# A change to a kernel

A Trainium2 kernel in raw Bass. Each change is traced through the code before it is run; then its result is given, and at the end why.

## The inputs

From the reference program:

~~~python
D_MODEL = 1024
BATCH = 1
SEQ = 256
DEPTH = 2
EPS = 1e-6
ROPE_THETA = 10000.0
D_FF = 2816
CONV_K = 4
BLOCK = 128
D_MIX = 2 * D_MODEL
SSD_WIDTH = D_MIX // 2
SSD_HEAD_DIM = 64
SSD_HEADS = SSD_WIDTH // SSD_HEAD_DIM
SSD_GROUPS = 2
SSD_STATE = 128
SSD_CONV_DIM = SSD_WIDTH + 2 * SSD_GROUPS * SSD_STATE
SSD_CHUNK = 128
ML_WIDTH = D_MIX - SSD_WIDTH
ML_HEADS = 4
ML_V_DIM = ML_WIDTH // ML_HEADS
ML_QK_DIM = ML_V_DIM // 2
ML_CHUNK = 128
HY_SPLITS = (SSD_WIDTH, SSD_CONV_DIM, SSD_HEADS, ML_HEADS * ML_QK_DIM, ML_HEADS * ML_QK_DIM,
             ML_WIDTH, ML_WIDTH, ML_HEADS, ML_HEADS)
HY_IN = sum(HY_SPLITS)
ATT_HEAD_DIM = 64
ATT_HEADS = D_MODEL // ATT_HEAD_DIM
IDX_HEADS = ATT_HEADS // 2
IDX_DIM = ATT_HEAD_DIM
TOPK_MAX = 256
SA_SPLITS = (ATT_HEADS * ATT_HEAD_DIM, ATT_HEAD_DIM, ATT_HEAD_DIM, IDX_HEADS * IDX_DIM, IDX_DIM, IDX_HEADS)
SA_IN = sum(SA_SPLITS)
N_EVEN = (DEPTH + 1) // 2
N_ODD = DEPTH // 2
GRID_W = 64
NA_HEADS = 8
NA_HEAD_DIM = 64
def setup_inputs(seed=0):
    out = dict(first_inputs(seed))
    for name, value in second_inputs(seed + 1).items():
        if name != "x":
            out[name + "_2"] = value
    return out
def setup_inputs(seed=0):
    import zlib
    import numpy as np
    out = dict(_drawn_inputs(seed))
    spreads = {}
    factors = {'hy_conv_b': 2.89,
     'hy_d_skip': 3.611,
     'hy_igate_bias': 64.0,
     'hy_mlstm_norm': 3.438,
     'sa_q_norm': 8.0,
     'sa_k_norm': 8.0,
     'na_q_norm_2': 8.0,
     'na_k_norm_2': 8.0,
     'na_rpb_2': 5.971,
     'gla_gf_up_2': 2.669,
     'gla_gf_bias_2': 22.546,
     'gla_gb_bias_2': 43.04,
     'gla_out_norm_2': 3.886,
     'mla_cq_norm_2': 8.0,
     'mla_ckv_norm_2': 8.0,
     'mla_q_norm_2': 8.0,
     'mla_k_norm_2': 8.0,
     'ffn2_norm_2': 2.696,
     'gla_gb_up_2': 8.0}
    for name, (base, spread) in spreads.items():
        noise = np.random.default_rng([zlib.crc32(name.encode()), seed]).standard_normal(out[name].shape)
        drawn = base * np.exp(spread * noise) if base else spread * noise
        out[name] = __import__('jax').numpy.asarray(drawn.astype(out[name].dtype))
    for name, factor in factors.items():
        out[name] = (out[name] * factor).astype(out[name].dtype)
    return out
~~~

## The kernel

This version passes the check below. Parts that the changes do not touch are left out, as marked.

~~~python
from contextlib import ExitStack
import concourse.bass as bass
import numpy as np
from concourse import mybir
F32 = mybir.dt.float32
F32R = mybir.dt.float32r
BF16 = mybir.dt.bfloat16
I32 = mybir.dt.int32
ALU = mybir.AluOpType
ACT = mybir.ActivationFunctionType
AX = mybir.AxisListType
P = 128
S = 256
TT = S // P
D = 1024
KD = D // P
# ... lines 17 to 24 left out
COLS = 256
# ... lines 26 to 66 left out
WIDE = 512
Z_HALF = (Z_IN - Z_GL) // 2
Z_FIRST_KS = ((0, 3), (3, 6), (6, KD))
G_FFN, G_MIX, G_FFN1, G_MIX2, G_FFN2 = 0, 32, 48, 64, 80
G_CW, G_CB, G_SSD, G_ML, G_GLA, G_CQ, G_CKV = 96, 144, 156, 164, 172, 174, 178
G_MQ, G_MK, G_NQ, G_NK = 182, 184, 186, 188
N_GA, N_GB = 96, 94
# ... lines 74 to 104 left out
    for at, m in ((C_LE, i <= j), (C_GT, i > j), (C_GE, i >= j), (C_LT, i < j)):
# ... lines 106 to 116 left out
        self.at = {}
    def __call__(self, sem, n=1):
        self.at[sem.name] = self.at.get(sem.name, 0) + n
        return self.at[sem.name]
class Banks:
    def __init__(self):
        self.next, self.uses, self.filled = 0, [0] * 4, [0] * 4
    def take(self, by_piece=False):
        b = self.next
        self.next = (b + 1) % 4
# ... lines 127 to 129 left out
    def skip(self, n):
        self.next = (self.next + n) % 4
# ... lines 132 to 134 left out
        self.see, self.banks, self.piece = Tally(), Banks(), 0
    def link(self, ins):
        ins.then_inc(self.step, 1)
        self.e.wait_ge(self.step, self.see(self.step))
# ... lines 139 to 141 left out
def two_blocks(nc, A, out):
    with ExitStack() as ctx:
        def sb(name, shape, dt=F32, where=ctx):
            return where.enter_context(nc.sbuf_tensor(name, shape, dt))
        def sem(name):
            return ctx.enter_context(nc.semaphore(name))
        xT = sb("xT", [P, KD, S])
        hT = sb("hT", [P, 2, KD, S], F32R)
# ... lines 150 to 163 left out
        gain = sb("gain", [P, N_GA + N_GB])
# ... lines 165 to 172 left out
        squares = sb("squares", [P, 2048])
        sums = silu_gate[:, 1, 0:S]
# ... lines 175 to 180 left out
        down_rows = silu_gate[:, 1, :].rearrange("p (f s) -> p f s", f=2)
        square_rows = squares[:, :].rearrange("p (b f s) -> p b f s", b=4, f=2)
# ... lines 183 to 186 left out
        acc = ctx.enter_context(nc.psum_tensor("acc", [P, 4, 512], F32))
        bank = ctx.enter_context(nc.psum_tensor("bank", [P, 4, 512], F32))
# ... lines 189 to 233 left out
        with ExitStack() as m:
# ... lines 235 to 238 left out
            with ExitStack() as g:
# ... lines 240 to 264 left out
            mla_scale = sb("mla_scale", [P, TT * MLA_H], where=m)
            with ExitStack() as g:
                na_bias = sb("na_bias", [P, NA_H, TT, S], where=g)
            with ExitStack() as g:
# ... lines 269 to 274 stand in the diff
            lv = z[:, :, Z_CQ:Z_CQ + 512].rearrange("p a (h d) -> p a h d", h=MLA_H)
            qr, kr = (gt[:, n, 0:512].rearrange("p (a c) -> p a c", a=TT) for n in range(2))
            k_turned = gt[:, 0, 768:896].rearrange("p (a c) -> p a c", a=TT)
            k_squares = mix[:, 0, :]
# ... lines 279 to 285 left out
            am = squares[:, 0:512].rearrange("p (d a n) -> p d a n", d=2, a=TT)
            glT = mix[0:16, 1, 0:512].rearrange("p (d s) -> p d s", d=2)
            gl_rows = mix[0:17, 1, 0:512].rearrange("p (d s) -> p d s", d=2)
            gqT, gkT = (squares[:, n:n + 512].rearrange("p (j s) -> p j s", j=2) for n in (1024, 1536))
            a_in = squares[:, 1024:2048].rearrange("p (h a n) -> p h a n", h=GLA_H, a=TT)
# ... lines 291 to 295 left out
        piece_done = sem("piece_done")
# ... lines 297 to 325 left out
        down_low, down_added, first_full, first_ready = (
            sem("down_low_rows"), sem("down_added"), sem("last_pair_first_full"), sem("last_pair_first_ready"))
        x_flipped, last_full, out_ready = sem("x_flipped"), sem("last_rows_full"), sem("out_rows_ready")
        acc_full, acc_taken = sem("acc_full"), sem("acc_taken")
        x_ready, hT_hi, hT_ready = sem("x_ready"), sem("hT_hi"), sem("hT_ready")
        x_squares, sums_ready, sums_full = sem("x_squares"), sem("sums_ready"), sem("sums_full")
        totals_taken, gains_full, gains_taken = sem("totals_taken"), sem("gains_full"), sem("gains_taken")
# ... lines 333 to 338 stand in the diff
            sem("hy_gate_in"), sem("hy_gate_log"), sem("hy_decay_in"), sem("hy_decay_exp"))
        hy_bc, hy_xs, hy_xde, hy_weighed, hy_diag = (
            sem("hy_bc_made"), sem("hy_xs_made"), sem("hy_xde_made"), sem("hy_weighed"), sem("hy_diag_made"))
        hy_gated, hy_squares, hy_roots, hy_y = sem("hy_gated"), sem("hy_squares"), sem("hy_roots"), sem("hy_y_made")
# ... lines 343 to 360 left out
        def halves(b, w=COLS):
            return bank[:, b, :].rearrange("p (a c) -> p a c", a=2)[:, :, 0:w]
# ... lines 363 to 381 left out
        def load(t, src):
            n = t.piece
            t.piece += 1
            t.e.wait_ge(piece_done, n + 1)
            k = src.shape[1]
            dst = raw[:, n % SLOTS, 0:k * src.shape[2]].rearrange("p (k c) -> p k c", k=k)
            t.e.dma_start(dst, src).then_inc(raw_in[n % SLOTS], 16)
        def cols_of(w, c, n=COLS):
            return w.rearrange("(k p) c -> p k c", p=P)[:, :, bass.ds(c, n)]
        def rows_of(w, r, n=D):
            return w.rearrange("(k p) c -> p k c", p=P)[:, bass.ds(r, 2), 0:n]
        def load_cols(t, w, c, n=COLS):
            load(t, cols_of(w, c, n))
        def load_rows(t, w, r, n=D):
            load(t, rows_of(w, r, n))
# ... lines 397 to 401 left out
        def split_lo(t, n):
            if n < len(PIECES):
                size = PIECES[n]
                t.e.wait_ge(hi_ready, n + 1)
                t.e.tensor_tensor(part_lo[:, n % SLOTS, 0:size], raw[:, n % SLOTS, 0:size],
                                  part_hi[:, n % SLOTS, 0:size].bitcast(F32), ALU.subtract).then_inc(lo_ready, 1)
        def next_hi(t):
            t.piece += 1
            split_hi(t, t.piece - 1 + LEAD)
        def next_lo(t):
            t.piece += 1
            split_lo(t, t.piece - 1 + LEAD)
        def through(t):
            return SLOTS + t.piece
        def arrived(t):
            n = t.piece
            t.piece += 1
            t.e.wait_ge(lo_ready, n + 1)
            return n % SLOTS
# ... lines 421 to 423 left out
        def slot_cols(s, part, w=COLS):
            return parts[part][:, s, 0:KD * w].rearrange("p (k c) -> p k c", k=KD)
        def slot_rows(s, part, n=D):
            return parts[part][:, s, 0:2 * n].rearrange("p (k c) -> p k c", k=2)
        PASSES = ((0, 0), (0, 1), (1, 0))
        def opening_half(v, g):
            return v[:, 0, g * KD * COLS // 2:(g + 1) * KD * COLS // 2]
        def load_opening(t, w):
            for g, landed in ((0, first_raw), (1, raw_in[0])):
# ... lines 433 to 436 left out
                t.e.dma_start(opening_half(raw, g).rearrange("p (k c) -> p k c", k=KD // 2),
                              cols_of(w, 0)[:, g * KD // 2:(g + 1) * KD // 2, :]).then_inc(landed, 16)
# ... lines 439 to 442 left out
        def split_lo_opening(t, g):
            t.e.wait_ge(hi_ready if g else first_hi, 1)
            t.e.tensor_tensor(opening_half(part_lo, g), opening_half(raw, g), opening_half(part_hi, g).bitcast(F32),
                              ALU.subtract).then_inc(lo_ready if g else first_lo, 1)
        def ffn_sync(t, wg, wu, wd, last=False):
# ... lines 448 to 468 left out
        def high_of(banks):
            return banks[:, :, 0:S]
        def low_of(banks):
            return banks[:, :, S:2 * S]
        def down_banks(b):
            return (acc, bank, bank, acc)[b][:, (0, 0, 2, 2)[b]:(2, 2, 4, 4)[b], :]
        def ffn_up(t, c, s, which, between=None, narrow_first=None):
# ... lines 476 to 479 left out
            def wide(first):
                for f in range(2):
                    for k in range(KD):
                        mm = pe.matmul(tiles[:, f, :].rearrange("p (h s) -> p h s", h=2),
                                       slot_cols(s, 0)[:, k, f * P:(f + 1) * P], hT[:, :, k, :], start=(first and k == 0),
                                       stop=(not first and k == KD - 1), skip_group_check=True)
                return mm
            def narrow(first):
                for f in range(2):
                    for k in range(KD):
                        mm = pe.matmul(tiles[:, f, 0:S], slot_cols(s, 1)[:, k, f * P:(f + 1) * P], hT[:, 0, k, :],
                                       start=(first and k == 0), stop=(not first and k == KD - 1), skip_group_check=True)
                return mm
# ... lines 493 to 502 left out
        def ffn_up_first(t, s, hi_k, both_k):
            pe = t.e
            def narrow(f, ks):
                for k in ks:
                    if f == 0:
                        hi_k(k)
                    pe.matmul(up_banks(0, 0)[:, f, 0:S], slot_cols(s, 1)[:, k, f * P:(f + 1) * P], hT[:, 0, k, :],
                              start=(k == 0), stop=False, skip_group_check=True)
# ... lines 511 to 527 left out
        def ffn_up_opening(t, hi_k, both_k):
            pe = t.e
            for g in range(2):
                ks = range(g * KD // 2, (g + 1) * KD // 2)
# ... lines 532 to 548 left out
        def down_tile(pe, rows_hl, moving, d, first, last, passes=PASSES):
            for g, w in passes:
                mm = pe.matmul(acc[:, d // 2, (d % 2) * S:(d % 2 + 1) * S], rows_hl(w)[:, d * P:(d + 1) * P], moving(g),
                               start=(first and d % 2 == 0 and g + w == 0), stop=(last and g == 1),
                               skip_group_check=True)
            return mm
        def ffn_down(t, b, s, k0, k1, split_end):
# ... lines 556 to 558 left out
            def wide(f, first):
                for k in range(k0, k1):
                    mm = pe.matmul(tiles[:, f, :].rearrange("p (h s) -> p h s", h=2),
                                   slot_cols(s, 0)[:, k - k0, f * P:(f + 1) * P], ff[:, :, k, :], start=(first and k == 0),
                                   stop=(not first and k == FF_K - 1), skip_group_check=True)
                return mm
            def narrow(f, first):
                for k in range(k0, k1):
                    mm = pe.matmul(tiles[:, f, 0:S], slot_cols(s, 1)[:, k - k0, f * P:(f + 1) * P], ff[:, 0, k, :],
                                   start=(first and k == 0), stop=(not first and k == FF_K - 1), skip_group_check=True)
                return mm
            if split_end:
                wide(0, True)
                narrow(0, False).then_inc(first_full, 1)
# ... lines 573 to 585 left out
        def ffn_tensor(t, k):
# ... lines 587 to 590 left out
            else:
                ffn_up_first(t, arrived(t), *hT_waits(t))
# ... lines 593 to 598 left out
            for c in range(1, CHUNKS):
                for which in range(2):
                    if k == 0 and c == 1 and which == 0:
                        pe.wait_ge(acc_taken, 4 * t.acc_uses)
# ... lines 603 to 605 left out
                    if c == 1 and which == 0:
                        pe.wait_ge(acc_taken, 4 * t.acc_uses)
# ... lines 608 to 631 left out
        def last_down_tensor(t, done):
            pe = t.e
            def product(a, h, s, k0, k1, c, w, apart=False):
                out = bank[:, 0, 0:w] if apart else acc[:, 2 * h + a, c:c + w]
                for g, part in PASSES:
                    for k in range(k0, k1):
                        mm = pe.matmul(out, ff[:, g, k, a * P:(a + 1) * P],
                                       parts[part][:, s, (k - k0) * WIDE + c:(k - k0) * WIDE + c + w],
                                       start=(k == (k0 if apart else 0) and g + part == 0), stop=(k == FF_K - 1 and g == 1),
                                       skip_group_check=True)
                return mm
            for h in range(2):
                pe.wait_ge(up_out if h else gate_out, done + CHUNKS - 1)
                for j, (k0, k1) in enumerate(LAST_KS):
# ... lines 646 to 648 left out
                    if h and k1 == FF_K:
                        product(0, h, s, k0, k1, 0, WIDE).then_inc(last_full, 1)
# ... lines 651 to 668 left out
        def ffn_scalar(t, k):
            act = t.e
            p = t.piece
            for c in range(CHUNKS):
# ... lines 673 to 677 left out
                else:
                    act.wait_ge(sums_ready, 3 * (k // 2) + 2 * (k % 2) + 1)
                act.activation(low_rows[:, 0, :, :], low_of(up_banks(c, 0)), ACT.Copy).then_inc(gate_low, 1)
# ... lines 681 to 688 left out
                act.activation(low_rows[:, 1, :, :], low_of(up_banks(c, 1)), ACT.Copy).then_inc(up_low, 1)
# ... lines 690 to 704 left out
        def ffn_down_scalar(t, at):
            act = t.e
            def high(k):
                act.activation(hT[:, 0, k, :], xT[:, k, :], ACT.Copy, scale=gain[:, at + k:at + k + 1]).then_inc(hT_hi, 1)
            def low_out(f0, f1):
                act.activation(down_rows[:, f0:f1, :], low_of(down_banks(b))[:, f0:f1, :], ACT.Copy).then_inc(down_low, 1)
            for b in range(4):
                next_hi(t)
                next_hi(t)
                if b < 3:
# ... lines 715 to 717 left out
                    act.wait_ge(x_ready, t.see(x_ready))
                    high(2 * b)
                    high(2 * b + 1)
                else:
                    act.wait_ge(first_ready, t.see(first_ready))
                    high(2 * b)
                    act.wait_ge(x_ready, t.see(x_ready))
                    high(2 * b + 1)
                act.activation(square_rows[:, b, :, :], xT[:, 2 * b:2 * b + 2, :], ACT.Square).then_inc(x_squares, 1)
# ... lines 727 to 761 left out
        def ffn_vector(t, k):
            dve = t.e
            p = t.piece
            for c in range(CHUNKS):
# ... lines 766 to 769 left out
                dve.tensor_tensor(v, high_of(up_banks(c, 0)), low_rows[:, 0, :, :], ALU.add).then_inc(gate_out, 1)
# ... lines 771 to 783 left out
                dve.tensor_tensor(up_rows, high_of(up_banks(c, 1)), low_rows[:, 1, :, :], ALU.add).then_inc(up_out, 1)
# ... lines 785 to 807 left out
        def ffn_down_vector(t, at):
            dve = t.e
            def added(k0, k1, sig):
                v, f0, f1 = xT[:, k0:k1, :], k0 % 2, k0 % 2 + k1 - k0
                dve.wait_ge(down_low, t.see(down_low))
                dve.scalar_tensor_tensor(v, high_of(down_banks(b))[:, f0:f1, :], 0.5, v, ALU.mult, ALU.add)\
                    .then_inc(down_added, 1)
                dve.wait_ge(down_added, t.see(down_added))
                dve.scalar_tensor_tensor(v, down_rows[:, f0:f1, :], 0.5, v, ALU.mult, ALU.add).then_inc(sig, 1)
                dve.wait_ge(sig, t.see(sig))
            def both_added(f, sig):
                v = xT[:, 2 * b + f, :]
                dve.scalar_tensor_tensor(v, low_of(down_banks(b))[:, f, :], 0.5, v, ALU.mult, ALU.add).then_inc(down_added, 1)
                dve.wait_ge(down_added, t.see(down_added))
                dve.scalar_tensor_tensor(v, high_of(down_banks(b))[:, f, :], 0.5, v, ALU.mult, ALU.add).then_inc(sig, 1)
                dve.wait_ge(sig, t.see(sig))
            def low(k):
                dve.wait_ge(hT_hi, t.see(hT_hi))
                dve.scalar_tensor_tensor(hT[:, 1, k, :], xT[:, k, :], gain[:, at + k:at + k + 1],
                                         hT[:, 0, k, :].bitcast(F32), ALU.mult, ALU.subtract).then_inc(hT_ready, 1)
# ... lines 828 to 893 left out
        def pre_scalar(t, at):
            act = t.e
            for b in range(4):
                act.wait_ge(x_ready, t.see(x_ready))
                for k in (2 * b, 2 * b + 1):
                    act.activation(hT[:, 0, k, :], xT[:, k, :], ACT.Copy, scale=gain[:, at + k:at + k + 1])\
                        .then_inc(hT_hi, 1)
            act.activation(squares[:, :], xT[:, :, :].rearrange("p k s -> p (k s)"), ACT.Square).then_inc(x_squares, 1)
            if t.piece:
                next_hi(t)
# ... lines 904 to 925 left out
        def pre_vector(t, at, scale):
            dve = t.e
            def add(b):
                add_vector(t, b, scale)
            def low(b):
                dve.wait_ge(hT_hi, t.see(hT_hi, 2))
                for k in (2 * b, 2 * b + 1):
                    dve.scalar_tensor_tensor(hT[:, 1, k, :], xT[:, k, :], gain[:, at + k:at + k + 1],
                                             hT[:, 0, k, :].bitcast(F32), ALU.mult, ALU.subtract).then_inc(hT_ready, 1)
            add(0)
            for b in range(1, 4):
                add(b)
                low(b - 1)
            low(3)
            next_lo(t)
            sums_vector(t)
            next_lo(t)
# ... lines 943 to 1020 left out
        def flip_out(t, dst, n, scale, rows_out, mine):
            for k0 in range(0, n, 2):
# ... lines 1023 to 1026 left out
                ks = range(k0, min(k0 + 2, n))
# ... lines 1028 to 1039 left out
        def flip_scalar(t, dst, n, scale=None, rows_out=P):
# ... lines 1041 to 1051 left out
        def flip_vector(t, dst, n, scale=None, rows_out=P):
# ... lines 1053 to 1056 left out
        def split_flip_scalar(t, dst, n, scale=None):
# ... lines 1058 to 1065 left out
        def split_flip_vector(t, dst, n, scale=None, signal=True):
# ... lines 1067 to 1117 left out
        def slot_part(s, part, k, w):
            return parts[part][:, s, 0:k * w].rearrange("p (k c) -> p k c", k=k)
# ... lines 1120 to 1160 left out
        def project_rows_vector(t, dsts, scale=1.0):
# ... lines 1162 to 1182 left out
        def down_scalar(t, n, to_x=False):
            for _ in range(n // 2 - (1 if to_x else 0)):
                next_hi(t)
        def down_vector(t, n):
            for _ in range(n // 2 - 2):
                next_lo(t)
# ... lines 1189 to 1213 left out
        def out_piece(t, actT, k0, first=False, last=False, halfway=None):
# ... lines 1215 to 1225 left out
        def hybrid_tensor(t):
# ... lines 1227 to 1302 left out
            def spread(n, h):
# ... lines 1304 to 1307 left out
                pe.matmul(bank_of(b).rearrange("p (k n) -> p k n", k=4), hy_ident[:, :], masks, start=False, stop=True,
                          skip_group_check=True).then_inc(full[b], 1)
# ... lines 1310 to 1591 left out
        def hybrid_vector(t):
# ... lines 1593 to 1621 left out
            first = []
# ... lines 1623 to 1654 left out
            for c in range(TT):
                cc = slice(c * P, (c + 1) * P)
                last = c * P + P - 1
# ... lines 1658 to 1798 left out
            d0 = hden[:, 0, :].rearrange("p (c h) -> p c h", c=TT)
# ... lines 1800 to 1870 left out
        def out_rows_tail(t):
# ... lines 1872 to 1874 left out
            for d, k in order:
# ... lines 1876 to 1878 left out
                if k == 7 and d in (1, 3, 5):
                    mm.then_inc(acc_full, 1)
            mm.then_inc(piece_done, 1)
        def sparse_tensor(t):
# ... lines 1883 to 1902 left out
            pe.wait_ge(acc_taken, 4 * t.acc_uses)
# ... lines 1904 to 1996 left out
        def head_views(ap, at, heads, d=64):
# ... lines 1998 to 2004 left out
        def flip_scaled_scalar(t, dst, n, scale=1.0):
# ... lines 2006 to 2012 left out
        def sparse_scalar(t):
# ... lines 2014 to 2041 left out
            act.activation(squares[:, 1024:1024 + TT * 64].rearrange("p (a d) -> p a d", a=TT), sa[:, :, SA_K:SA_K + 64],
                           ACT.Square).then_inc(squares_ready, 1)
            diagonals(0)
            first = out_of(3)
# ... lines 2046 to 2048 left out
            act.wait_ge(*first)
# ... lines 2050 to 2087 left out
            last = out_of(6)
# ... lines 2089 to 2095 left out
            for j in range(1, SA_H // 2 + 2):
# ... lines 2097 to 2104 left out
                if j == 1:
                    act.wait_ge(*last)
# ... lines 2107 to 2110 left out
                if j > 1:
                    act.wait_ge(sa_value, j - 1)
                    act.activation(hT[:, 0, j - 2, :], bank[:, value_bank, 0:S], ACT.Copy).then_inc(sa_out_hi, 1)
# ... lines 2114 to 2121 left out
        def sparse_vector(t):
# ... lines 2123 to 2160 left out
            dve.sem_inc(flip_src, 2)
# ... lines 2162 to 2175 left out
            dve.sem_inc(flip_src, 1)
            first = head_views(sa, 0, 8)
# ... lines 2178 to 2189 left out
            dve.sem_inc(flip_src, 2)
# ... lines 2191 to 2194 left out
            dve.sem_inc(norm_src, 1)
# ... lines 2196 to 2246 left out
            for j in range(SA_H // 2 + 2):
# ... lines 2248 to 2255 left out
                if j > 1:
                    dve.wait_ge(sa_out_hi, j - 1)
                    dve.tensor_tensor(hT[:, 1, j - 2, :], bank[:, value_bank, 0:S], hT[:, 0, j - 2, :].bitcast(F32),
                                      ALU.subtract).then_inc(sa_out_lo, 1)
# ... lines 2260 to 2272 left out
        def triple_sync(t, l):
            w = A["w_in_2"][l]
            def load_gates(n):
                for i in range(2):
                    load_pair(t, w, Z_GT + n * D + i * WIDE)
            for k0, k1 in Z_FIRST_KS:
                load(t, cols_of(w, Z_GL, 2 * Z_HALF)[:, k0:k1, :])
            load_pair(t, w, Z_NQ)
            load_rows(t, A["mla_w_uq_2"][l], 0, MLA_H * MLA_QK)
            load_rows(t, A["mla_w_ukv_2"][l], 0)
# ... lines 2283 to 2285 left out
            for r in (0, 2):
                load_rows(t, A["w_br_na_2"][l], r)
            load_gates(1)
            for r in (0, 2):
                load_rows(t, A["w_br_gla_2"][l], r)
# ... lines 2291 to 2298 stand in the diff
            return taken[b], t.banks.uses[b]
        def flip_banks(t, src, n, rows_out=P, order=None):
            pe, made = t.e, []
            for k0 in range(0, n, 2):
# ... lines 2303 to 2310 left out
        def gate_scalar(t, n, pair):
            if n in (2, 4):
                t.e.wait_ge(gt_free, t.see(gt_free))
            c = n % 2 * WIDE
            pair_scalar(t, pair, gt[:, :, c:c + WIDE], t.piece + 1, ACT.Tanh, root_half)
        def branch_tensor(t, k0, second_half=None):
# ... lines 2317 to 2319 left out
            s = arrived(t)
            for a in range(TT):
                if a and second_half:
                    second_half()
                for k in (k0, k0 + 1):
                    for g, w in PASSES:
# ... lines 2326 to 2329 left out
                if k0 and a == 0:
                    mm.then_inc(acc_full, 1)
            mm.then_inc(piece_done, 1)
        def branch_halves_tensor(t, k0):
# ... lines 2334 to 2337 left out
            for n in range(2):
# ... lines 2339 to 2344 left out
                if k0 and n == 0:
                    mm.then_inc(acc_full, 1)
            mm.then_inc(piece_done, 1)
        def combine(t, n, parts=(0, 1)):
            dve = t.e
            for a in parts:
                if a == 0:
                    dve.wait_ge(acc_full, t.see(acc_full))
                else:
                    dve.wait_ge(piece_done, through(t))
# ... lines 2355 to 2360 left out
            dve.sem_inc(acc_taken, 4)
            t.see(acc_taken, 4)
            dve.sem_inc(gt_free, 1)
        def combine_half(t, n):
            dve = t.e
            if n == 0:
                dve.wait_ge(acc_full, t.see(acc_full))
            else:
                dve.wait_ge(piece_done, through(t))
# ... lines 2370 to 2373 left out
            dve.sem_inc(acc_taken, 2)
# ... lines 2375 to 2381 left out
        def na_tensor(t, l, pair):
            pe = t.e
            base, pairs = NA_H * l, NA_H // 2 * l
            last = None
            lo = lambda h: 64 * (h % 2)
            def fill(i):
# ... lines 2388 to 2410 left out
                if i == 9:
                    last = arrived(t)
                if i >= 9:
                    pair_tensor(t, pair, 1, last, (i - 9,))
            for i in range(NA_H + 3):
# ... lines 2416 to 2426 left out
                if i >= 4 and i % 2 == 0:
# ... lines 2428 to 2431 left out
                    for st in range(TT):
                        for h in (h0, h0 + 1):
                            r = lo(h)
                            mm = pe.matmul(acc[r:r + 64, 3, 0:S], z[:, st, Z_NV + h * 64:Z_NV + (h + 1) * 64],
                                           soft_pT[:, h % 2, st * S:(st + 1) * S], start=(st == 0), stop=(st == TT - 1),
                                           skip_group_check=True)
# ... lines 2438 to 2558 left out
        def grow(t):
# ... lines 2560 to 2571 left out
            dve.sem_inc(gla_qk, 1)
# ... lines 2573 to 2649 left out
        def gla_vector(t, l):
# ... lines 2651 to 2653 left out
            for d in range(2):
# ... lines 2655 to 2671 left out
                dve.sem_inc(taken[of_half[1 - c % 2]], 1)
# ... lines 2673 to 2679 left out
            dve.sem_inc(gla_state, 1)
# ... lines 2681 to 2845 left out
        def triple_tensor(t, l):
# ... lines 2847 to 2850 left out
            first = [claim(t, by_piece=(j == 3)) for j in range(4)]
# ... lines 2852 to 2873 left out
            pe.wait_ge(acc_taken, 4 * t.acc_uses)
# ... lines 2875 to 2908 left out
            t.banks.skip(2)
# ... lines 2910 to 2915 left out
            t.banks.skip(2)
# ... lines 2917 to 2926 left out
            def flip_mix(half):
                pe.wait_ge(mix_ready, t.see(mix_ready))
                for k0 in (4 * half, 4 * half + 2):
                    b = claim(t)
                    for k in (k0, k0 + 1):
                        for a in range(TT):
                            mm = pe.transpose(bank[:, b, (k - k0) * S + a * P:(k - k0) * S + (a + 1) * P],
# ... lines 2934 to 2970 stand in the diff
            next_hi(t)
            next_hi(t)
            act.wait_ge(root_col_ready, t.see(root_col_ready))
            for j, b in enumerate(first):
# ... lines 2975 to 2981 left out
            for b in first:
                act.wait_ge(*evicted(t, b))
            for i in range(2):
                for a in range(TT):
                    o = 2 * i + a
                    ins = act.activation(squares[:, o * 256:(o + 1) * 256], z[:, a, Z_CQ + i * 256:Z_CQ + (i + 1) * 256],
                                         ACT.Square, accum_out=stat[:, 0, 24 + o:25 + o])
# ... lines 2989 to 2997 left out
            pair_scalar(t, pair, z[:, :, Z_NQ:Z_NQ + WIDE], t.piece)
# ... lines 2999 to 3001 left out
            for i, n in enumerate((3, 4)):
                for c in range(n):
                    if c == n - 1:
                        b = t.banks.take(by_piece=True)
                        next_hi(t)
                        act.wait_ge(piece_done, through(t))
# ... lines 3008 to 3037 left out
            pair_scalar(t, pair, z[:, :, Z_GR:Z_GR + WIDE], t.piece)
            pair = take_pair(t)
            next_hi(t)
            flip_out(t, lqT, 4, gain[:, G_MQ + l:G_MQ + l + 1], P, 0)
            t.piece += 1
            pair_scalar(t, pair, z[:, :, Z_NV:Z_NV + WIDE], t.piece)
            t.banks.skip(2)
            flip_out(t, lkT, 4, gain[:, G_MK + l:G_MK + l + 1], P, 0)
# ... lines 3046 to 3053 left out
            pair_scalar(t, pair, z[:, :, Z_GQ:Z_GQ + WIDE], t.piece)
            t.banks.skip(2)
            flip_out(t, na_qT, 4, gain[:, G_NQ + l:G_NQ + l + 1], P, 0)
            flip_out(t, na_kT, 4, gain[:, G_NK + l:G_NK + l + 1], P, 0)
            split_hi(t, t.piece - 1 + LEAD)
            pair = take_pair(t)
            next_hi(t)
# ... lines 3061 to 3072 stand in the diff
        def triple_vector(t, l):
            dve = t.e
            t.link(dve.memset(gl_rows, 1.0))
            root_col_vector(t, acc[:, 0, :])
# ... lines 3077 to 3085 left out
            dve.sem_inc(c_roots, 1)
# ... lines 3087 to 3113 left out
            dve.sem_inc(norm_src, 1)
# ... lines 3115 to 3151 left out
            flip_out(t, lqT, 4, gain[:, G_MQ + l:G_MQ + l + 1], P, 1)
            t.banks.skip(2)
            next_lo(t)
            flip_out(t, lkT, 4, gain[:, G_MK + l:G_MK + l + 1], P, 1)
            take_pair(t)
            norm_heads(Z_NK, k_made, wanted=True)
            dve.sem_inc(na_src, 1)
            t.banks.take()
            b = filled(t)
            dve.tensor_copy(lkrT[:, :, :], halves(b)).then_inc(taken[b], 1)
            next_lo(t)
            t.banks.skip(2)
            flip_out(t, na_qT, 4, gain[:, G_NQ + l:G_NQ + l + 1], P, 1)
            flip_out(t, na_kT, 4, gain[:, G_NK + l:G_NK + l + 1], P, 1)
            next_lo(t)
            dve.wait_ge(gl_log, t.see(gl_log))
            for d in range(2):
                ins = dve.scalar_tensor_tensor(gg[:, d, :, :], g_raw[:, d, :, :], 0.0, ge[:, d, :, :], ALU.min,
                                               ALU.subtract)
            ins.then_inc(gl_decays, 1)
            take_pair(t)
            next_lo(t)
            dve.wait_ge(bias_ready, l + 1)
            na_vector(t, l)
            gla_vector(t, l)
# ... lines 3177 to 3191 stand in the diff
            FFNS.append((A["ffn1_w1_2"][l], A["ffn1_w3_2"][l], A["ffn1_w2_2"][l], G_FFN1 + 8 * l))
            FFNS.append((A["ffn2_w1_2"][l], A["ffn2_w3_2"][l], A["ffn2_w2_2"][l], G_FFN2 + 8 * l))
        MIXERS = [(G_MIX, hybrid_sync, hybrid_tensor, hybrid_scalar, hybrid_vector, ()),
                  (G_MIX + 8, sparse_sync, sparse_tensor, sparse_scalar, sparse_vector, ())]
# ... lines 3196 to 3210 left out
        def setup_vector(t):
# ... lines 3212 to 3214 left out
            dve.tensor_tensor(w_gates_s[:, 1, :, :], w_gates[:, :, :], w_gates_s[:, 0, :, :].bitcast(F32), ALU.subtract)
# ... lines 3216 to 3235 left out
            dve.sem_inc(to_act, 1)
# ... lines 3237 to 3253 left out
        at = 0
# ... lines 3255 to 3259 left out
        at = 0
# ... lines 3261 to 3289 left out
        def _(act):
# ... lines 3291 to 3294 left out
            act.activation(gain[:, 0:N_GF], bank[:, b, 0:N_GF], ACT.Copy).then_inc(taken[b], 1)
            act.wait_ge(taken[b], t.banks.uses[b])
            for b in range(4):
                act.wait_ge(acc_full, b + 1)
                for k in (2 * b, 2 * b + 1):
                    act.activation(hT[:, 0, k, :], acc_pair(b)[:, k % 2, :], ACT.Copy, scale=gain[:, k:k + 1])\
                        .then_inc(hT_hi, 1)
                if b % 2:
                    split_hi_opening(t, b // 2)
            act.wait_ge(hT_ready, KD // 2)
            act.activation(squares[:, 0:1024], acc[:, 0:2, :].rearrange("p b n -> p (b n)"), ACT.Square).then_inc(x_first_squares, 1)
            split_hi(t, 1)
            act.wait_ge(hT_ready, KD)
            act.activation(squares[:, 1024:2048], acc[:, 2:4, :].rearrange("p b n -> p (b n)"), ACT.Square).then_inc(x_squares, 1)
            act.activation(xT[:, 4:8, :].rearrange("p k s -> p (k s)"), acc[:, 2:4, :].rearrange("p b n -> p (b n)"), ACT.Copy)\
                .then_inc(x_late, 1)
            t.see(x_ready, 4)
            split_hi(t, 2)
            for n in range(4):
# ... lines 3314 to 3320 stand in the diff
            last_down_scalar(t)
        @block.gpsimd
        def _(pool):
            t = Thread(pool, steps["pool"])
# ... lines 3325 to 3348 left out
            turned = [sa_rt[:, n * 512:(n + 1) * 512].rearrange("p (a h c) -> p a h c", a=TT, h=8) for n in range(4)]
# ... lines 3350 to 3361 left out
            for l in range(DEPTH):
# ... lines 3363 to 3381 left out
                pool.sem_inc(bias_ready, 1)
        @block.vector
        def _(dve):
# ... lines 3385 to 3394 left out
            def low_part(k):
                if k % 2 == 0:
                    dve.wait_ge(hT_hi, t.see(hT_hi, 2))
                dve.scalar_tensor_tensor(hT[:, 1, k, :], acc_pair(k // 2)[:, k % 2, :], gain[:, k:k + 1],
                                         hT[:, 0, k, :].bitcast(F32), ALU.mult, ALU.subtract).then_inc(hT_ready, 1)
# ... lines 3400 to 3408 left out
            dve.sem_inc(x_ready, 2)
            dve.sem_inc(acc_taken, 2)
            for counted in (acc_full, acc_taken, x_ready):
# ... lines 3412 to 3414 left out
            for n in range(4):
                ffn_vector(t, 2 * n)
                if n == 0:
                    dve.wait_ge(to_dve, t.see(to_dve))
                ffn_down_vector(t, MIXERS[n][0])
# ... lines 3420 to 3426 stand in the diff
            last_down_vector(t)
        @block.tensor
        def _(pe):
            t = Thread(pe, steps["pe"])
            t.acc_uses = t.roots = 0
            pe.sem_inc(piece_done, SLOTS)
# ... lines 3433 to 3439 left out
            for c in range(4):
# ... lines 3441 to 3451 left out
                mm.then_inc(acc_full, 1)
# ... lines 3453 to 3481 left out
~~~

## The check

Each version is built for the chip and then run in the instruction-level simulator with its race detector on. The run must end, and the outputs must be finite and agree with the reference within bounds. A version can fail by a data race, a semaphore race, a deadlock, NaN or inf, wrong values, a read of memory that it has not written, or a refusal by the build. The simulator fills memory that was never written with NaN and refuses most reads of bytes that still belong to an earlier tile.

## Change 1, to the kernel above

~~~diff
--- before.py
+++ after.py
@@ -269,6 +269,8 @@
                 ep = sb("ep", [P, 2, 2, S], where=g)
                 em = sb("em", [P, 2, 2, S], where=g)
                 go = sb("go", [P, TT, GLA_H, P], where=g)
+            with ExitStack() as g:
+                mixT = sb("mixT", [P, 2, KD, S], F32R, where=g)
             brT = branch[:, :, :, :]
             lq = soft[:, :, :, :].rearrange("p n a s -> p (n a s)").rearrange("p (a c) -> p a c", a=TT)
             lk = soft_pT[:, :, :].rearrange("p a (h d) -> p a h d", h=MLA_H)
@@ -333,6 +335,7 @@
         root_col_ready, root_row_full, root_row_ready = sem("root_col_ready"), sem("root_row_full"), sem("root_row_ready")
         gate_scaled, gate_out, up_out = sem("gate_scaled"), sem("gate_out"), sem("up_out")
         mix_ready, mix_hi = sem("mix_ready"), sem("mix_hi")
+        mix_pair_full = sem("mix_out_second_pair_full")
         hy_split = sem("hy_rows_split")
         hy_rows_in, hy_tap, hy_conv = sem("hy_rows_in"), sem("hy_tap_made"), sem("hy_conv_made")
         hy_gate_in, hy_gate_log, hy_decay_in, hy_decay_exp = (
@@ -2291,8 +2294,11 @@
             load_gates(2)
             for r in (0, 2):
                 load_rows(t, A["w_br_mla_2"][l], r)
-            for r in range(0, 8, 2):
-                load_rows(t, A["w_out_2"][l], r)
+            w = A["w_out_2"][l]
+            load(t, cols_of(w, COLS, WIDE)[:, 0:4, :])
+            load_cols(t, w, 0)
+            load(t, cols_of(w, COLS, WIDE)[:, 4:8, :])
+            load_cols(t, w, COLS + WIDE)
         def later_loaded(l):
             return 16 * (SA_LATER + LAYER_LATER * (l + 1))
         def evicted(t, b):
@@ -2934,37 +2940,72 @@
                                               mix[:, a, k * P:(k + 1) * P], ident)
                     mm.then_inc(full[b], 1)
                     banks.append(evicted(t, b))
-            def out_tile(s, d, k, passes=PASSES):
-                return down_tile(pe, lambda w: slot_rows(s, w)[:, k % 2, :], lambda g: hT[:, g, k, :], d, k == 0,
-                                 k == KD - 1, passes)
+            def out_bank(d):
+                return bank[:, d, :] if d < 2 else acc[:, d - 2, :] if d < 6 else bank[:, d - 4, :]
+            def wide(d, weights, ks, first=False, last=False):
+                for k in ks:
+                    mm = pe.matmul(out_bank(d).rearrange("p (h s) -> p h s", h=2), weights(0, d, k), mixT[:, :, k, :],
+                                   start=(first and k == ks[0]), stop=(last and k == ks[-1]), skip_group_check=True)
+                return mm
+            def narrow(d, weights, ks, first=False, last=False):
+                for k in ks:
+                    mm = pe.matmul(out_bank(d)[:, 0:S], weights(1, d, k), mixT[:, 0, k, :],
+                                   start=(first and k == ks[0]), stop=(last and k == ks[-1]), skip_group_check=True)
+                return mm
+            def half_rows(s, k0):
+                return lambda part, d, k: slot_part(s, part, 4, WIDE)[:, k - k0, (d - 2) * P:(d - 1) * P]
+            def all_rows(s, d0):
+                return lambda part, d, k: slot_cols(s, part)[:, k, (d - d0) * P:(d - d0 + 1) * P]
+            turned = t.banks.next
+            t.banks.skip(-turned % 4)
             flip_mix(0)
-            s = arrived(t)
+            w = half_rows(arrived(t), 0)
             pe.wait_ge(acc_taken, 4 * t.acc_uses - 2)
-            pe.wait_ge(mix_hi, 4 * l + 1)
-            for d in range(4):
-                for k in (0, 1):
-                    out_tile(s, d, k, ((0, 0), (0, 1)))
-            pe.wait_ge(*banks[0])
-            for d in range(4):
-                for k in (0, 1):
-                    out_tile(s, d, k, ((1, 0),))
+            for i in range(2):
+                pe.wait_ge(mix_hi, 4 * l + i + 1)
+                for d in (2, 3):
+                    narrow(d, w, (2 * i, 2 * i + 1), first=(i == 0))
+            for i in range(2):
+                pe.wait_ge(*banks[i])
+                for d in (2, 3):
+                    wide(d, w, (2 * i, 2 * i + 1))
             pe.wait_ge(acc_taken, 4 * t.acc_uses)
             t.acc_uses += 1
-            for d in range(4, KD):
-                for k in (0, 1):
-                    mm = out_tile(s, d, k)
+            for d in (4, 5):
+                wide(d, w, range(0, 4), first=True)
+            for d in (4, 5):
+                mm = narrow(d, w, range(0, 4))
             mm.then_inc(piece_done, 1)
             flip_mix(1)
-            for k0 in range(2, KD, 2):
-                s = arrived(t)
-                for d in range(KD):
-                    for k in (k0, k0 + 1):
-                        if d == 0:
-                            pe.wait_ge(*banks[k // 2])
-                        mm = out_tile(s, d, k)
-                    if k0 == KD - 2 and d in (1, 3, 5):
-                        mm.then_inc(acc_full, 1)
-                mm.then_inc(piece_done, 1)
+            w = all_rows(arrived(t), 0)
+            for d in (0, 1):
+                narrow(d, w, range(0, 4), first=True)
+            for d in (0, 1):
+                wide(d, w, range(0, 4))
+            for i in (2, 3):
+                pe.wait_ge(*banks[i])
+                for d in (0, 1):
+                    wide(d, w, (2 * i, 2 * i + 1))
+            for d in (0, 1):
+                mm = narrow(d, w, range(4, 8), last=True)
+            mm.then_inc(piece_done, 1)
+            w = half_rows(arrived(t), 4)
+            for d in (2, 3):
+                narrow(d, w, range(4, 8))
+            for d in (2, 3):
+                mm = wide(d, w, range(4, 8), last=True)
+            mm.then_inc(mix_pair_full, 1)
+            for d in (4, 5):
+                wide(d, w, range(4, 8))
+            for d in (4, 5):
+                mm = narrow(d, w, range(4, 8), last=True)
+            mm.then_inc(piece_done, 1)
+            w = all_rows(arrived(t), 6)
+            narrow(6, w, range(KD), first=True)
+            wide(6, w, range(KD), last=True).then_inc(first_full, 1)
+            wide(7, w, range(KD), first=True)
+            narrow(7, w, range(KD), last=True).then_inc(piece_done, 1)
+            t.banks.skip(turned)
         def triple_scalar(t, l):
             act = t.e
             first = [t.banks.take(by_piece=(j == 3)) for j in range(4)]
@@ -3061,12 +3102,91 @@
             na_scalar(t, l, pair)
             gla_scalar(t, l)
             mla_scalar(t, l)
+            turned = t.banks.next
+            t.banks.skip(-turned % 4)
             for k0 in range(0, KD, 2):
                 if k0 == 4:
                     next_hi(t)
                 b = filled(t)
-                act.activation(hT[:, 0, k0:k0 + 2, :], halves(b), ACT.Copy, scale=0.5).then_inc(mix_hi, 1)
-            down_scalar(t, KD, to_x=True)
+                act.activation(mixT[:, 0, k0:k0 + 2, :], halves(b), ACT.Copy, scale=0.5).then_inc(mix_hi, 1)
+            t.banks.skip(turned)
+            mix_out_scalar(t, l)
+        def mix_out_banks(b):
+            return (bank, acc, acc, bank)[b][:, (0, 0, 2, 2)[b]:(2, 2, 4, 4)[b], :]
+        def mix_out_scalar(t, l):
+            act = t.e
+            at = G_FFN2 + 8 * l
+            def high(k):
+                act.activation(hT[:, 0, k, :], xT[:, k, :], ACT.Copy, scale=gain[:, at + k:at + k + 1]).then_inc(hT_hi, 1)
+            next_hi(t)
+            next_hi(t)
+            for b in range(4):
+                if b < 3:
+                    if b == 0:
+                        act.wait_ge(piece_done, through(t))
+                    elif b == 1:
+                        act.wait_ge(mix_pair_full, l + 1)
+                    else:
+                        act.wait_ge(piece_done, through(t))
+                    act.activation(down_rows[:, :, :], low_of(mix_out_banks(b)), ACT.Copy).then_inc(down_low, 1)
+                    if b != 1:
+                        next_hi(t)
+                else:
+                    act.wait_ge(first_ready, t.see(first_ready))
+                    high(2 * b)
+                act.wait_ge(x_ready, t.see(x_ready))
+                if b < 3:
+                    high(2 * b)
+                high(2 * b + 1)
+                act.activation(square_rows[:, b, :, :], xT[:, 2 * b:2 * b + 2, :], ACT.Square).then_inc(x_squares, 1)
+        def mix_out_vector(t, l):
+            dve = t.e
+            at = G_FFN2 + 8 * l
+            def both_added(f, sig):
+                v = xT[:, 6 + f, :]
+                dve.tensor_tensor(v, low_of(mix_out_banks(3))[:, f, :], v, ALU.add).then_inc(down_added, 1)
+                dve.wait_ge(down_added, t.see(down_added))
+                dve.tensor_tensor(v, high_of(mix_out_banks(3))[:, f, :], v, ALU.add).then_inc(sig, 1)
+                dve.wait_ge(sig, t.see(sig))
+            def low(k):
+                dve.wait_ge(hT_hi, t.see(hT_hi))
+                dve.scalar_tensor_tensor(hT[:, 1, k, :], xT[:, k, :], gain[:, at + k:at + k + 1],
+                                         hT[:, 0, k, :].bitcast(F32), ALU.mult, ALU.subtract).then_inc(hT_ready, 1)
+            next_lo(t)
+            next_lo(t)
+            for b in range(4):
+                if b < 3:
+                    if b == 0:
+                        dve.wait_ge(piece_done, through(t))
+                    elif b == 1:
+                        dve.wait_ge(mix_pair_full, l + 1)
+                    else:
+                        dve.wait_ge(piece_done, through(t))
+                    v = xT[:, 2 * b:2 * b + 2, :]
+                    dve.wait_ge(down_low, t.see(down_low))
+                    dve.tensor_tensor(v, high_of(mix_out_banks(b)), v, ALU.add).then_inc(down_added, 1)
+                    dve.wait_ge(down_added, t.see(down_added))
+                    dve.tensor_tensor(v, down_rows[:, :, :], v, ALU.add).then_inc(x_ready, 1)
+                    dve.wait_ge(x_ready, t.see(x_ready))
+                    if b:
+                        dve.sem_inc(acc_taken, 2)
+                        t.see(acc_taken, 2)
+                    if b != 1:
+                        next_lo(t)
+                    low(2 * b)
+                    low(2 * b + 1)
+                else:
+                    dve.wait_ge(first_full, t.see(first_full))
+                    both_added(0, first_ready)
+                    low(2 * b)
+                    dve.wait_ge(piece_done, through(t))
+                    both_added(1, x_ready)
+                    low(2 * b + 1)
+                dve.wait_ge(x_squares, t.see(x_squares))
+                if b:
+                    t.link(dve.tensor_tensor(square_rows[:, 0, :, :], square_rows[:, 0, :, :], square_rows[:, b, :, :],
+                                             ALU.add))
+            dve.tensor_tensor(sums[:, :], squares[:, 0:S], squares[:, S:2 * S], ALU.add).then_inc(sums_ready, 1)
         def c_gain(l, k):
             at = (G_CQ if k < 2 else G_CKV) + 2 * l + k % 2
             return gain[:, at:at + 1]
@@ -3177,15 +3297,18 @@
             mla_vector(t, l)
             t.piece += 1
             combine_half(t, 0)
+            turned = t.banks.next
+            t.banks.skip(-turned % 4)
             for k0 in range(0, KD, 2):
                 if k0 == 4:
                     combine_half(t, 1)
                     split_lo(t, t.piece - 1 + LEAD)
                 b = filled(t)
                 dve.wait_ge(mix_hi, t.see(mix_hi))
-                dve.scalar_tensor_tensor(hT[:, 1, k0:k0 + 2, :], halves(b), 0.5, hT[:, 0, k0:k0 + 2, :].bitcast(F32),
+                dve.scalar_tensor_tensor(mixT[:, 1, k0:k0 + 2, :], halves(b), 0.5, mixT[:, 0, k0:k0 + 2, :].bitcast(F32),
                                          ALU.mult, ALU.subtract).then_inc(taken[b], 1)
-            down_vector(t, KD)
+            t.banks.skip(turned)
+            mix_out_vector(t, l)
         FFNS = [(A["ffn_w_gate"][l, i], A["ffn_w_up"][l, i], A["ffn_w_down"][l, i], G_FFN + 8 * (2 * l + i))
                 for l in range(DEPTH) for i in range(2)]
         for l in range(DEPTH):
@@ -3314,7 +3437,8 @@
                 ffn_scalar(t, 2 * n)
                 ffn_down_scalar(t, MIXERS[n][0])
                 MIXERS[n][3](t, *MIXERS[n][5])
-                pre_scalar(t, FFNS[2 * n + 1][3])
+                if n < 2:
+                    pre_scalar(t, FFNS[2 * n + 1][3])
                 ffn_scalar(t, 2 * n + 1)
                 if n < 3:
                     ffn_down_scalar(t, FFNS[2 * n + 2][3])
@@ -3420,7 +3544,8 @@
                 MIXERS[n][4](t, *MIXERS[n][5])
                 if n in (1, 2):
                     dve.sem_inc(bias_room, 1)
-                pre_vector(t, FFNS[2 * n + 1][3], 1.0)
+                if n < 2:
+                    pre_vector(t, FFNS[2 * n + 1][3], 1.0)
                 ffn_vector(t, 2 * n + 1)
                 if n < 3:
                     ffn_down_vector(t, FFNS[2 * n + 2][3])
~~~

### Trace

1. Hunks in order.
- `mixT`, F32R [P,2,KD,S], is placed in a fresh stack `g` inside `m`.
- New semaphore `mix_pair_full`.
- `triple_sync` loads `w_out_2` as four column or half-row pieces.
- `triple_tensor`'s output product is rewritten over `bank[0..3]` and `acc[0..3]`, with `mixT` as the moving operand.
- `triple_scalar` and `triple_vector` write `mixT`, turn the bank ring to 0 and back, then call the new `mix_out_scalar` and `mix_out_vector`.
- `pre_scalar` and `pre_vector` run only for `n < 2`.

2. Space and lifetime of `mixT`. It takes 2*8*256*4 = 16384 bytes per partition. `na_bias` is [P,8,2,256] F32, also 16384 bytes, opened at the same stack depth after `mla_scale`, so the top of memory does not rise. Can the layer-1 bias overwrite `mixT` while it is being read? The pool's bias writing is gated by `bias_room`, which the vector thread raises after `triple_vector` returns. By then `mix_out_vector` at b=3 has passed `dve.wait_ge(piece_done, through(t))` for the last piece, hence after the last matmul that reads `mixT`. Earlier tenants (`na_bias`, `ep`, `em`, `go`) feed branches that were combined before `mix_ready`, and `mixT` is written only after the flips that wait on it. Closed.

3. Weight pieces. Sizes are 4*512, 8*256, 4*512 and 8*256: each 2048 elements, equal to the former 2*1024, so split sizes by `PIECES` still fit. Columns: piece A holds 256..767 for k 0..3, B holds 0..255, C holds 256..767 for k 4..7, E holds 768..1023. `half_rows` takes `(d - 2) * P` for d = 2..5, that is column 256+(d-2)*128 = 128d. `all_rows(s, 6)` begins at 768 = 6*128. Rebinding `w` in `triple_sync` could alter the `load_gates` closure, but its last call, `load_gates(2)`, precedes the rebinding. PE raises `piece_done` exactly four times.

4. Ring of banks. `t.banks.skip(-turned % 4)` gives next = 0 in all three threads, which already had to agree. `flip_mix(0)` claims 0 and 1, `flip_mix(1)` claims 2 and 3; four takes return next to 0, and `skip(turned)` restores the position. `skip` changes only `next`, and each of the three threads takes each bank once. Counts stay aligned.

5. Does the output overwrite a flip before it is evicted? d=0,1 write bank 0,1 in piece B. In piece A PE waited `banks[0]` and `banks[1]`, the vector engine's `taken`, raised after its low write, which itself followed `mix_hi`. d=6,7 write bank 2,3 in piece E; `banks[2]` and `banks[3]` were waited in B. d=2,3 use acc 0,1 after `4 * t.acc_uses - 2`; d=4,5 use acc 2,3 after the full count: the same banks as the old d<4 and d>=4. Closed.

6. Operands and accumulation. A: narrow on k 0,1 waits `mix_hi` 4l+1, on k 2,3 waits 4l+2, and reads only the high half. Wide reads both halves after `banks[i]`. For d=2, the first narrow has start=True, which clears the whole bank's bits and sets columns 0..255. The first wide, without start, adds on 0..255 and overwrites 256..511, then adds. The Trainium skill's PSUM page states this: without `first_mm`, add where the bit is set, overwrite where clear. d=4,5 start with wide, then narrow adds on 0..255. Each d has one start in its own bank, so no group clears another. Products are hi·hi + lo·hi in columns 0..255 and hi·lo in 256..511; `high_of` plus `low_of` is the three-pass sum. Each output is 512 fp32, one bank.

7. Piece counters. Let A have index M. Vector: `t.piece += 1` gives M, then four `next_lo` (two at the top, one at b=0, one at b=2) give M+4. Formerly: two from `down_vector`, two in `pre_vector`. Scalar: one at k0=4, two at the top, one at b=0, one at b=2: five. Formerly 1+3 and the `next_hi` printed in `pre_scalar`; the lines after that are left out, but five matches the vector thread's M-1 to M+4.
 At b=0 `through(t)` has piece M+2, so B is done, giving d=0,1. At b=2 it has M+3, so C is done, giving d=4,5. At b=3 it has M+4, so E is done. All match `mix_out_banks`.

8. Can `next_hi` block in a cycle? `next_hi` waits on a raw load, which at worst waits for the piece just counted (A, B, C, E in turn). A and B need the four evictions, all performed before `mix_out_*` by both threads. C's low half is split beside `combine_half(t, 1)`. E needs at most a split at the top of `mix_out`, whose worst wait is A or B. The output product waits on nothing else from `mix_out_*`. No cycle appears.

9. Epilogue. b=0: ACT copies low of bank 0,1 into `down_rows`; DVE waits `down_low`, adds high, waits, adds `down_rows`, raises `x_ready`. ACT waits `x_ready` before `high(0)`, so its b=1 overwrite of `down_rows` follows DVE's read. b=1 waits `mix_pair_full` l+1 (one increment per layer), while PE writes acc 2,3: different banks. b=2 is like b=0. b=3: d=6 is read after `first_full` while PE writes bank 3, another bank; d=7 after `piece_done`. No two engines read one bank unordered.

10. Tallies per layer: `x_ready` 4 raised, 4 seen by ACT and DVE; `first_ready` 1/1/1; `down_low` 3/3; `down_added` 5/5; `hT_hi` 8, seen singly 8 times; `x_squares` 4/4; `hT_ready` 8, as in `pre_vector`; `acc_taken` 2 at b=1 and 2 at b=2, matching one `acc_uses`. `acc_full` loses three increments together with its reader. `sums_ready` gets one, keeping `3 * (k // 2) + 2 * (k % 2) + 1`. Gains: FFNS[5] and FFNS[7] carry `G_FFN2 + 8 * l`, equal to `at`.

11. Same-engine reads after writes. The Vector page warns that the DRAIN does not make these safe. Each is followed by a wait: `down_added`, `x_ready`, `first_ready`, or `t.link` for the squares sum. The final `sums` write lands on `down_rows[:,0]`, last read at b=2 and waited through `x_ready`.

12. Next FFN's first chunk. `ffn_up_first` begins at high part 0, before b=1..3 are drained. Which banks is it on? `up_banks` is left out. The acc wait stands at c == 1, so c=0 is in `bank`; if `up_banks(0, 0)` is bank 0,1, then `high(0)` follows the b=0 `x_ready` and those banks are drained. The second pair would follow all `hT` parts, including `low(7)` after `both_added(1, x_ready)`. The `mix_out_banks` order suits this, but the bank index is not printed. acc at c=1 is covered by `acc_taken`.

13. `hT` and `squares` are now written before the output product ends. PE reads `mixT`, not `hT`, there; earlier hT projections precede A in PE order and are covered by `piece_done`. `squares` was used by GLA and MLA, finished before the flips.

14. Forecast: no fault is found in printed lines. The riskiest new access is the FFN's first write into bank 0,1 after the residual, closed by `high(0)` following `act.wait_ge(x_ready, t.see(x_ready))` as far as the lines print. Next is `mixT` over `na_bias`, closed by the last `piece_done` wait before `bias_room`. A pass is expected, with residual risk of a race at the FFN entrance.

Verdict before the run: it passes the check (chance of passing: 80 in 100).

### Result

The version passed the check. It also gave the right result on a Trainium2 chip.

## Why change 1 passed

A near version failed with a data race:

~~~text
PsumBankConflict: PSUM bank conflict (core 0): Activation READ(bank) and the earlier PE WRITE(bank) both use PSUM bank 4, partitions 0-31, and nothing orders them: the earlier instruction is PE instruction #11985 and engine Activation is only synchronized with PE instructions through #11973.
Prior Instruction I-21830 :  PE Matmult out=[dt.float32@bank_set:[[2048, 128], [1, 512]]] in=[dt.float32r@mixT_set+768:[[4096, 128], [2048, 2], [1, 256]], dt.float32r@part_hi_set+4864:[[8192, 128], [1, 128]]] start_tensor_calc=False stop_tensor_calc=False tile_size=(128, 128) tile_position=(0, 0) 
[cut]
~~~

From that version to this one:

~~~diff
--- before.py
+++ after.py
@@ -2957,5 +2957,6 @@
             def all_rows(s, d0):
                 return lambda part, d, k: slot_cols(s, part)[:, k, (d - d0) * P:(d - d0 + 1) * P]
-            t.banks.skip(1)
+            turned = t.banks.next
+            t.banks.skip(-turned % 4)
             flip_mix(0)
             w = half_rows(arrived(t), 0)
@@ -3005,5 +3006,5 @@
             wide(7, w, range(KD), first=True)
             narrow(7, w, range(KD), last=True).then_inc(piece_done, 1)
-            t.banks.skip(3)
+            t.banks.skip(turned)
         def triple_scalar(t, l):
             act = t.e
@@ -3102,5 +3103,6 @@
             gla_scalar(t, l)
             mla_scalar(t, l)
-            t.banks.skip(1)
+            turned = t.banks.next
+            t.banks.skip(-turned % 4)
             for k0 in range(0, KD, 2):
                 if k0 == 4:
@@ -3108,5 +3110,5 @@
                 b = filled(t)
                 act.activation(mixT[:, 0, k0:k0 + 2, :], halves(b), ACT.Copy, scale=0.5).then_inc(mix_hi, 1)
-            t.banks.skip(3)
+            t.banks.skip(turned)
             mix_out_scalar(t, l)
         def mix_out_banks(b):
@@ -3296,5 +3298,6 @@
             t.piece += 1
             combine_half(t, 0)
-            t.banks.skip(1)
+            turned = t.banks.next
+            t.banks.skip(-turned % 4)
             for k0 in range(0, KD, 2):
                 if k0 == 4:
@@ -3305,5 +3308,5 @@
                 dve.scalar_tensor_tensor(mixT[:, 1, k0:k0 + 2, :], halves(b), 0.5, mixT[:, 0, k0:k0 + 2, :].bitcast(F32),
                                          ALU.mult, ALU.subtract).then_inc(taken[b], 1)
-            t.banks.skip(3)
+            t.banks.skip(turned)
             mix_out_vector(t, l)
         FFNS = [(A["ffn_w_gate"][l, i], A["ffn_w_up"][l, i], A["ffn_w_down"][l, i], G_FFN + 8 * (2 * l + i))
~~~

The output tiles sit at fixed places: `out_bank` puts d=0,1 in `bank[0]`, `bank[1]` and d=6,7 in `bank[2]`, `bank[3]`, while the four mix flips go wherever the ring stands. Piece B writes d=0,1 after waiting only for `banks[0]` and `banks[1]`, the first two flips. That is enough only if those flips used banks 0 and 1. `t.banks.skip(-turned % 4)`, in all three threads, makes this true from any ring position.

The near version used `skip(1)`, right only from position 3. Its message shows a Matmult with `mixT_set+768` (k=3, both halves) and weight offset 4864 = 4096+768, so d=0: piece B's wide product into `bank[0]`, PSUM bank 4. The Activation read is likely the `mixT` copy of a later flip held in that bank. If every matmul and transpose counts once, eight narrow and four wide matmuls make #11985-12 = #11973 the last flip transpose. That fits a start at bank 1, with the fourth flip in bank 0. The ring position itself is not printed.

The deciding rule comes from the PSUM page and the message: two engines on one bank and quadrant must be ordered.

The trace in hindsight. Steps 4 and 5 decided it: "next = 0 in all three threads", then the evictions waited before d=0,1 and d=6,7 are written. The near version breaks that alignment, although step 14 ranked the FFN entrance as the riskier access. Step 8 rests on `LEAD`, which is not printed. Step 12 guessed the first banks of `up_banks`, and step 13 relied on earlier hT readers that are left out. The pass settles the doubts of steps 8, 12 and 13 for the simulator; the right result on the chip was one reported outcome, not a proof of ordering on every schedule.

To carry over. When a product moves into fixed PSUM banks that a rotating allocator also hands out, work out the ring position at entry and check that the eviction waited for belongs to the bank being overwritten.
